# A change to a kernel

A Trainium2 kernel in Tile. Each change is traced through the code before it is run; then its result is given, and at the end why.

## The inputs

From the reference program:

~~~python
D_MODEL = 1024
BATCH = 1
SEQ = 512
DEPTH = 2
GRID_W = 64
CTX_LEN = 256
NA_HEAD_DIM = 64
NA_HEADS = (D_MODEL // 2) // NA_HEAD_DIM
NA_WIDTH = NA_HEADS * NA_HEAD_DIM
NA_KH = 8
NA_KW = 16
ML_HEAD_DIM = 128
ML_HEADS = (D_MODEL // 2) // ML_HEAD_DIM
ML_WIDTH = ML_HEADS * ML_HEAD_DIM
ML_CHUNK = 128
ML_GATE_CAP = 15.0
AB_IN_WIDTH = 3 * NA_WIDTH + 4 * ML_WIDTH + 4 * ML_HEADS
RW_HEAD_DIM = 64
RW_HEADS = D_MODEL // RW_HEAD_DIM
RW_DECAY_LORA = 64
RW_AAA_LORA = 64
RW_GATE_LORA = 160
RW_GN_EPS = 64e-5
D_FF = 4 * D_MODEL
ROPE_BASE = 10000.0
NORM_EPS = 1e-6
DEPTH_2 = 1
GLA_HEADS = 4
GLA_DK = 64
GLA_DV = 128
GLA_KEY = GLA_HEADS * GLA_DK
GLA_VAL = GLA_HEADS * GLA_DV
GLA_RANK = 16
GLA_CHUNK = 64
GATE_NORMALIZER = 16.0
POOL_WINDOWS = (2, 4, 8, 16)
POOL_GROUPS = 4
POOL_CH = 128
POOL_WIDTH = POOL_GROUPS * POOL_CH
N_BRANCHES = 2
N_EXPERTS = 16
D_EXPERT = 1024
EC_CAPACITY = 2
EPS = 1e-6
CTX_COLS = (GLA_KEY, GLA_VAL, GLA_RANK, GLA_RANK)
def setup_inputs(seed=0):
    out = dict(first_inputs(seed))
    for name, value in second_inputs(seed + 1).items():
        if name != "x":
            out[name + "_2"] = value
    return out
def setup_inputs(seed=0):
    import zlib
    import numpy as np
    out = dict(_drawn_inputs(seed))
    spreads = {}
    factors = {'na_q_norm': 8.0,
     'na_k_norm': 8.0,
     'na_rpb': 8.0,
     'ml_head_norm': 8.0,
     'rw_w1': 8.0,
     'rw_w2': 8.0,
     'rw_a0': 7.735,
     'rw_lnx_w': 6.684,
     'rw_lnx_b': 8.0,
     'ctx_2': 5.042,
     'c_ctx_2': 6.586,
     'ada_b_2': 3.948,
     'norm1_g_2': 8.0,
     'norm2_g_2': 8.0,
     'b_decay_2': 8.0,
     'gla_norm_g_2': 8.0,
     'pool_scale_2': 3.976,
     'final_norm_g_2': 2.858}
    for name, (base, spread) in spreads.items():
        noise = np.random.default_rng([zlib.crc32(name.encode()), seed]).standard_normal(out[name].shape)
        drawn = base * np.exp(spread * noise) if base else spread * noise
        out[name] = jnp.asarray(drawn.astype(out[name].dtype))
    for name, factor in factors.items():
        out[name] = (out[name] * factor).astype(out[name].dtype)
    return out
~~~

## The kernel

This version passes the check below. Parts that the changes do not touch are left out, as marked.

~~~python
import math
from contextlib import ExitStack
from functools import partial
import numpy as np
import concourse.bass as bass
import concourse.tile as tile
from concourse import mybir
F32 = mybir.dt.float32
F32R = mybir.dt.float32r
F16 = mybir.dt.float16
BF = mybir.dt.bfloat16
AF = mybir.ActivationFunctionType
ALU = mybir.AluOpType
AX = mybir.AxisListType
PSUM = bass.MemoryType.PSUM
T = 512
TC = 256
TT = T + TC
D = 1024
KD = D // 128
# ... lines 21 to 41 left out
        self.parts, self.at, self.n = [], {}, 0
# ... lines 43 to 46 left out
        self.at[name] = (self.n, self.n + a.shape[1])
# ... lines 48 to 82 left out
def constants_rw():
# ... lines 84 to 86 left out
    up, low = t[None, :] > q[:, None], t[None, :] < q[:, None]
# ... lines 88 to 177 left out
def layout(v):
# ... lines 179 to 194 left out
    for i, n in enumerate("rkv"):
        o["rw_" + n] = chunk_w(v["rw_w_rkv"][0][i])
    for n in ("w1", "a1"):
# ... lines 198 to 203 left out
    o["rw_g2"] = np.stack([g2[:128], np.concatenate([g2[128:]] * 3 + [np.zeros((32, D), g2.dtype)])])
    o["rw_o"] = chunk_w(v["rw_w_o"][0])
    o["ada2"] = np.ascontiguousarray(v["ada_w_2"][0].T).reshape(48, 128, D)
    c = np.stack([v["c"][0], v["c_ctx"], v["c_2"][0], v["c_ctx_2"]]).reshape(2, 2, 1, D).transpose(0, 2, 1, 3)
    o["cond"] = np.ascontiguousarray(np.broadcast_to(c, (2, 128, 2, D)))
# ... lines 209 to 221 left out
    for n in ("gate", "up", "down"):
        o["e_" + n] = chunk_e(v[f"w_{n}_e_2"][0])
    o["slots"] = np.ascontiguousarray(np.broadcast_to(np.arange(T, dtype=np.float32), (128, T)))
    for i in range(2):
        o[f"mlp1_{i}"] = chunk_w(v["mlp_w1"][i])
# ... lines 227 to 232 stand in the diff
AB_ORDER = """
d00 d01 d02 p00 d10 p01 p02 d11 p03 a0a a0b a0c a0d a0e a0f d12 a0g a0h a0i d20 a0j p10 d21 a0k a0l p11 d22
p12 g p13 a1a a1b a1c a1d d30 a1e a1f a1g p20 a1h a1i d31 a1j p21 a1k p22 a1l p23 a2a a2b a2c a2d a2e a2f a2g
a2h a2i a2j d32 a2k m00 p30 m01 p31 p32 a2l m02 p33 a3a a3b a3c a3d m03 a3e a3f a3g a3h a3i a3j a3k a3l m10 h0
# ... lines 237 to 240 left out
class Kern:
    def __init__(self, ctx, tc, ins, at, taps=None):
        self.tc, self.nc, self.i, self.taps = tc, tc.nc, ins, taps or {}
        self.cat, self.pat, self.cabt, self.crwt, self.crwh, self.cb2t = at
        self.n = 0
        self.tb = 6
        e = ctx.enter_context
        self.const = e(tc.tile_pool(name="const", bufs=1, reuse_waits="tile"))
# ... lines 249 to 251 left out
        self.small = e(tc.tile_pool(name="small", bufs=2, reuse_waits="tile"))
        nc = self.nc
        nca, npa = ins["consts"].shape[1], ins["params"].shape[1]
        self.P = self.const.tile([128, npa], F32, name="params")
        nc.sync.dma_start(self.P, ins["params"])
        self.C = self.const.tile([128, nca], F32, name="consts")
        nc.scalar.dma_start(self.C, ins["consts"])
# ... lines 259 to 265 left out
        self.ada = {}
    def open_w(self):
# ... lines 268 to 271 left out
        self.ps = e(tc.tile_pool(name=self.uid("ps"), bufs=4, space=PSUM, reuse_waits="tile"))
        self.acc = e(tc.tile_pool(name=self.uid("acc"), bufs=2, space=PSUM, reuse_waits="tile"))
    def open_x(self, width):
        tc = self.tc
        self.xw = width
        self.xst, self.wts = ExitStack(), ExitStack()
        if width:
            self.xp = self.xst.enter_context(tc.tile_pool(name=self.uid("xp"), bufs=KD, side="right", reuse_waits="tile"))
        self.wraw = self.wts.enter_context(tc.tile_pool(name=self.uid("wraw"), bufs=3, side="right", reuse_waits="tile"))
        self.wspl = self.wts.enter_context(tc.tile_pool(name=self.uid("wspl"), bufs=2, side="right", reuse_waits="tile"))
    def close_x(self):
        self.wts.close()
        self.xst.close()
    def close_w(self):
        self.close_x()
        self.wst.close()
    def xtile(self, name):
        return self.xp.tile([128, self.xw], F32, tag="x", name=self.uid(name))
    def load_x(self, eng):
        self.x = [self.xtile("x") for k in range(KD)]
        for k in range(KD):
            eng.dma_start(self.x[k], self.i["xT"][k])
# ... lines 294 to 299 left out
    def uid(self, s):
        self.n += 1
        return f"{s}_{self.n}"
# ... lines 303 to 305 left out
            self.nc.sync.dma_start(o if idx is None else o[idx], ap)
    def bank(self, name="b"):
        return self.ps.tile([128, 512], F32, tag="ps", name=self.uid(name))
# ... lines 309 to 316 stand in the diff
        sl = self.const.tile([128, 4, 8], F32, name="silu_c")
        nc.scalar.activation(sl, src, AF.Silu)
        self.cc = self.const.tile([128, 8, 32], F32, name="cc")
# ... lines 320 to 322 left out
    def ada_param(self, j, pool, wtile):
        nc = self.nc
        out = self.ada[0, j] = self.const.tile([128, 8, 2], F32, name=f"ada0_{j}")
        b = self.p("ada_b0")[:, 8 * j:8 * j + 8]
        r = {}
        def products(h, i):
            if i == 0:
                r[h] = pool.tile([128, 512], F32, tag="adar", name=self.uid("adar"), bufs=2)
            pr = self.wide("adar")[:, :512]
# ... lines 332 to 342 left out
        def columns(h):
# ... lines 344 to 348 left out
            nc.vector.scalar_tensor_tensor(o, o, 1.0 if j in (1, 4) else 0.0,
                                           b[:, 4 * h:4 * h + 4, None].to_broadcast([128, 4, 2]),
                                           op0=ALU.add, op1=ALU.add)
        return [[partial(products, h, 0), partial(products, h, 1), partial(columns, h)] for h in range(2)]
    def ada_side(self, layer, pool):
        nc = self.nc
        cb = pool.tile([128, 2, D], F32, name="condb", bufs=1)
        nc.sync.dma_start(cb, self.i["cond"][layer - 1])
        nc.scalar.activation(cb, cb, AF.Silu)
        bias = self.p("ada_b_20" if layer == 2 else f"ada_b{layer}")
        def step(j, f):
            n = 2 if j < 2 else 1
            if f == 0:
                self.ada[layer, j] = self.const.tile([128, 8, 2], F32, name=f"ada{layer}_{j}")
            out = self.ada[layer, j]
            w = pool.tile([128, D], F32, tag="wside", name=self.uid("wside"), bufs=2)
            nc.sync.dma_start(w, self.i[f"ada{layer}"][8 * j + f])
            for q in range(n):
                o = pool.tile([128, D], F32, tag="side", name=self.uid("side"), bufs=1)
                nc.vector.scalar_tensor_tensor(o, w, 1.0, cb[:, q, :], op0=ALU.mult, op1=ALU.mult, accum_out=out[:, f, q:q + 1])
            if f == 7:
                nc.vector.scalar_tensor_tensor(out[:, :, :n], out[:, :, :n], 1.0 if j in (1, 4) else 0.0,
                                               bias[:, 8 * j:8 * j + 8, None].to_broadcast([128, 8, n]),
                                               op0=ALU.add, op1=ALU.add)
        return [lambda j=j, f=f: step(j, f) for j in (1, 0, 2, 4, 3, 5) for f in range(8)]
    def split(self, src, hi, lo, eng=None):
        nc = self.nc
        nc.scalar.activation(hi, src, AF.Copy)
        (eng or nc.vector).tensor_tensor(lo, src, hi.bitcast(F32), op=ALU.subtract)
    def load_w(self, src, n):
        nc = self.nc
        w = self.wraw.tile([128, n], F32, tag="wraw", name=self.uid("w"))
        nc.sync.dma_start(w, src)
        h = self.wspl.tile([128, n], F32R, tag="wh", name=self.uid("wh"))
        l = self.wspl.tile([128, n], F32R, tag="wl", name=self.uid("wl"))
        self.split(w, h, l, nc.gpsimd)
        return h, l
    def dense(self, ps, w, act, parts, k0=0, first=True, last=True):
        nc = self.nc
        h, l = w
        nk = h.shape[1] // 128
# ... lines 390 to 397 stand in the diff
        n = srcs[0].shape[1]
        ws = ws or [self.load_w(src, n) for src in srcs]
        ps = [self.wide(name) for _ in srcs]
        for k in range(n // 128):
            for p, w in zip(ps, ws):
                self.dense(p, [t[:, 128 * k:128 * k + 128] for t in w], act, parts, k0=k, first=(k == 0), last=(k == n // 128 - 1))
        return ps
    def rstd_cols(self, ss, n, scale, nrows=128):
        nc = self.nc
        v = self.small.tile([128, 8], F32, tag="rs_v", name=self.uid("rsv"))[:nrows, :n]
        y = self.small.tile([128, 8], F32, tag="rs_y", name=self.uid("rsy"))[:nrows, :n]
        nc.vector.tensor_scalar(v, ss, scale, 1e-6, op0=ALU.mult, op1=ALU.add)
        self.rsqrt(y, v, self.small.tile([128, 12], F32, tag="rs_t", name=self.uid("rst"))[:nrows, :n], cols=True)
        return y
    def rsqrt(self, y, v, t, cols=False):
# ... lines 413 to 416 left out
        else:
            nc.scalar.activation(t, v, AF.Ln)
            nc.scalar.activation(y, t, AF.Exp, scale=-0.5)
# ... lines 420 to 423 left out
    def squares_add(self, acc, x, k, parts, tmp, eng=None):
        lo, hi = parts[0][0], parts[-1][1]
        if k == 0:
            self.nc.scalar.activation(acc[:, lo:hi], x[:, lo:hi], AF.Square)
            self.nc.scalar.activation(self.warm, acc[:, :1], AF.Sqrt)
            return
        sq = tmp("sq")
        self.nc.scalar.activation(sq[:, lo:hi], x[:, lo:hi], AF.Square)
        eng = self.nc.vector if eng is None or k == KD - 1 else eng
        eng.tensor_tensor(acc[:, lo:hi], acc[:, lo:hi], sq[:, lo:hi], op=ALU.add)
    def rstd_tokens(self, acc, parts):
        nc = self.nc
        pc, t = self.bank("ssc"), 0
        for a, b in parts:
            for c in range(a, b, 128):
                nc.tensor.matmul(pc[:, 2 * t:2 * t + 2], acc[:, c:c + 128], self.ones[:, :2], start=True, stop=True)
                t += 1
        return self.rstd_cols(pc[:, 0:2 * t:2], t, 1.0 / D)
    def rstd_banks(self, y, parts):
        out, t = [], 0
        for a, b in parts:
            r = self.bank("rstd")[:, :b - a]
            for c in range(0, b - a, 128):
                self.nc.tensor.transpose(r[:, c:c + 128], y[:, t:t + 1].to_broadcast([128, 128]), self.ident)
                t += 1
            out.append(r)
        return out
    def modulate(self, tiles, sh, sc1, parts, pool):
        nc = self.nc
        r = self.rstd_banks(self.y, parts)
        out = []
        for k in range(KD):
            t = pool.tile([128, TT], F32, tag="tmp", name=self.uid("modt"), bufs=self.tb)
            h = pool.tile([128, TT], F32R, tag="ah", name=self.uid("ah"), bufs=KD)
            l = pool.tile([128, TT], F32R, tag="al", name=self.uid("al"), bufs=KD)
            for q, (a, b) in enumerate(parts):
                nc.vector.scalar_tensor_tensor(t[:, a:b], tiles[k][:, a:b], sc1[:, k, q:q + 1], r[q],
                                               op0=ALU.mult, op1=ALU.mult)
                nc.scalar.activation(h[:, a:b], t[:, a:b], AF.Identity, bias=sh[:, k, q:q + 1])
                nc.vector.scalar_tensor_tensor(l[:, a:b], t[:, a:b], sh[:, k, q:q + 1], h[:, a:b].bitcast(F32),
# ... lines 464 to 469 stand in the diff
                                                op0=ALU.mult, op1=ALU.add)
    def mlp(self, layer, parts):
        nc, tc = self.nc, self.tc
        lo, hi = parts[0][0], parts[-1][1]
        sh, sc, gt = (self.ada[layer, j] for j in (3, 4, 5))
        with tc.tile_pool(name=f"mlp{layer}", bufs=2, reuse_waits="tile") as pool:
            side = self.ada_side(layer + 1, pool)
# ... lines 477 to 497 stand in the diff
                    if side:
                        side.pop(0)()
                return hid
            if layer == 1:
                for k in range(KD):
                    nc.sync.dma_start(self.x[k][:, T:], self.i["ctx2T"][k])
            for g in range(4):
                hid = up(g)
                if g == 3:
                    acc = tmp("acc")
                for f in range(KD):
                    w = self.load_w(w2[g, f], 1024)
                    ps = self.wide("dn")
                    self.dense(ps, w, hid, parts)
                    self.residual(self.x[f], ps, gt, f, parts)
                    if g == 3:
                        self.squares_add(acc, self.x[f], f, PARTS, tmp, nc.gpsimd)
                    if side:
# ... lines 516 to 521 stand in the diff
            def sqt(name):
                return pool.tile([128, TT], F32, tag="sq", name=self.uid(name), bufs=2)
            acc = pool.tile([128, TT], F32, name="acc", bufs=1)
            for k in range(KD):
                self.squares_add(acc, self.x[k], k, PARTS, sqt)
            self.y = self.rstd_tokens(acc, PARTS)
# ... lines 528 to 534 left out
                if late:
                    late()
                b()
                late = c
# ... lines 539 to 545 stand in the diff
            self.CB = {n: cab[:, a:b] for n, (a, b) in self.cabt.items()}
            qs8 = cp.tile([128, 1], F32, name="qn8")
            nc.vector.tensor_scalar(qs8, self.p("qn"), 0.125, None, op0=ALU.mult)
            act = self.modulate(self.x, self.ada[0, 0], self.ada[0, 1], PARTS, pool)
            def wside():
                return self.wraw.tile([128, 1024], F32, tag="wraw", name=self.uid("wada"))
            side = []
            for j in (2, 4, 3, 5):
                (a, b, c), (d, e, f) = self.ada_param(j, pool, wside)
                side += [a, b, partial(in_turn, d, c), e, f]
            cat = [self.xtile("cat") for f in range(8)]
            wi = self.i["ab_in"]
            first = dict(zip((0, 4), self.dense_pair("pqkv", [wi[0], wi[4]], act, PARTS)))
            def proj(f, name):
                if f in first:
                    return first.pop(f)
                ps = self.wide(name)
                self.dense(ps, self.load_w(wi[f], 1024), act, PARTS)
                if side and f != 8:
                    side.pop(0)()
# ... lines 566 to 568 left out
            def tmp(name):
                return pool.tile([128, TT], F32, tag="tmp", name=self.uid(name), bufs=6)
# ... lines 571 to 575 left out
            def gates():
                t = [num("gt").rearrange("p c t -> p (c t)")[:, :TT] for _ in range(4)]
                two = kw("gt").rearrange("p d c t -> p d (c t)")
                self.ml_gates(proj(28, "pg"), cp, t + [two[:, 0, :], two[:, 1, :]])
            def na_proj(f):
                st = {}
                def dense(g):
                    ps = proj(4 * g + f, "pqkv")
                    if g == 2:
                        vf = st["v"] = tmp("vf")
                        nc.scalar.activation(vf[:, :T].rearrange("p (c r) -> p r c", r=8),
                                             ps[:, :T].rearrange("p (r c) -> p r c", r=8), AF.Copy)
                        nc.scalar.activation(vf[:, T:], ps[:, T:], AF.Copy)
                        return
                    raw = pj("qk")
                    nc.vector.tensor_copy(raw[:, :T].rearrange("p (c r) -> p r c", r=8),
                                          ps[:, :T].rearrange("p (r c) -> p r c", r=8))
                    nc.scalar.activation(raw[:, T:], ps[:, T:], AF.Copy)
                    sq = tmp("sq")
                    nc.scalar.activation(sq, raw, AF.Square)
                    st[g] = (raw, sq)
# ... lines 597 to 606 left out
                def scale(g):
# ... lines 608 to 650 left out
            def na_attn(f):
                q, k, vt = na.pop(f)
                bias = []
# ... lines 654 to 696 left out
            def ml_proj(h):
                st = {}
                def qk(j):
                    ps = proj(12 + 4 * j + h, "pml")
                    raw = st[j] = pj("qkraw")
                    scale = 1.0 if j == 0 else 128.0 ** -0.5
# ... lines 703 to 709 left out
                def values():
# ... lines 711 to 728 left out
                    for s0, ns in ((0, 4), (4, 2)):
# ... lines 730 to 733 left out
                        nc.scalar.activation(vt[:, s0:s0 + ns, :128],
                                             pt[:, :128 * ns].rearrange("p (s d) -> p s d", d=128), AF.Copy)
# ... lines 736 to 748 left out
            for f in range(4):
                for n, l in zip("dpm", (*na_proj(f), ml_proj(f))):
                    steps.update({f"{n}{f}{i}": step for i, step in enumerate(l)})
            attn, ends = {}, {}
            def run(t):
# ... lines 754 to 760 left out
                elif t[0] == "h":
                    ends[f] = self.ml_head(f, ml.pop(f), num, tmp, cat[4 + f])
                elif t[0] == "e":
                    ends[f]()
                elif t[0] == "s":
                    for step in side[:]:
                        step()
                else:
                    steps[t]()
            for t in AB_ORDER.split():
# ... lines 771 to 791 stand in the diff
        gi, lf, b, m = (t[:64] for t in tiles[2:])
        nc.sync.dma_start(rst, self.i["c_rst"])
        gb = cp.tile([128, 1], F32, name="gb15")
        nc.vector.tensor_scalar(gb, self.p("gateb"), 1.0 / 15, None, op0=ALU.mult)
        nc.scalar.activation(th, ps, AF.Tanh, scale=1.0 / 15, bias=gb)
        nc.vector.tensor_scalar(gi, th[:64], 15.0, None, op0=ALU.mult)
        nc.scalar.activation(lf, th[64:], AF.Exp, scale=-15.0)
        nc.scalar.activation(lf, lf, AF.Ln, bias=1.0)
# ... lines 800 to 811 left out
        nc.vector.tensor_tensor(u[:64], b, m, op=ALU.subtract)
        nc.vector.tensor_tensor(gi, gi, b, op=ALU.subtract)
# ... lines 814 to 822 left out
        nc.vector.tensor_tensor(wi.rearrange("p (c t) -> p c t", t=128), u[:64].rearrange("p (c t) -> p c t", t=128),
                                ms[:, :, None].to_broadcast([64, 6, 128]), op=ALU.add)
        nc.scalar.activation(wi, wi, AF.Exp)
        nc.scalar.activation(m, m, AF.Exp, scale=-1.0)
# ... lines 827 to 833 left out
        for name, src in (("u", u[:64]), ("cv", gi), ("wi", wi), ("em", m), ("ws", b)):
# ... lines 835 to 842 left out
        for d, last in ((0, 127), (1, 0)):
# ... lines 844 to 846 left out
    def ml_head(self, h, qkv, ntile, tmp, out):
# ... lines 848 to 865 left out
        for c0, n in (seg[1], seg[0]):
            lo, w = 128 * c0, 128 * n
# ... lines 868 to 878 left out
        st = [None, None]
# ... lines 880 to 905 left out
        ss = self.small.tile([128, 8], F32, tag="hss", name=self.uid("hss"))
# ... lines 907 to 922 left out
        def finish():
            for c0, n in seg:
                lo, w = 128 * c0, 128 * n
# ... lines 926 to 931 left out
    def rw_mixer(self):
        nc, tc = self.nc, self.tc
        sh, sc, gt = (self.ada[1, j] for j in (0, 1, 2))
        LAT = PARTS[:1]
        with ExitStack() as st:
            cp = st.enter_context(tc.tile_pool(name="rw_c", bufs=1, reuse_waits="tile"))
# ... lines 938 to 940 left out
            C = {n: crw[:, a:b] for n, (a, b) in self.crwt.items()}
            crh = cp.tile([128, self.i["c_rwh"].shape[1]], F16, name="crwh")
            nc.sync.dma_start(crh, self.i["c_rwh"])
            H = {n: crh[:, a:b] for n, (a, b) in self.crwh.items()}
# ... lines 945 to 948 left out
            with tc.tile_pool(name="rw1", bufs=2, reuse_waits="tile") as pool:
# ... lines 950 to 953 left out
                def shift(k):
# ... lines 955 to 968 left out
                def tiles(i, parts, out):
                    lo, hi = parts[0][0], parts[-1][1]
# ... lines 971 to 973 left out
                        t = pool.tile([128, TT], F32, tag="tmp", name=self.uid("xs"), bufs=self.tb)
                        h = pool.tile([128, TT], F32R, tag="ah", name=self.uid("xh"), bufs=NX)
                        l = pool.tile([128, TT], F32R, tag="al", name=self.uid("xl"), bufs=NX)
# ... lines 977 to 987 left out
                class Stream:
# ... lines 989 to 991 left out
                    def step(st, n=KD):
                        for _ in range(n):
                            next(st.gen, None)
                        return st.act
# ... lines 996 to 998 left out
                def project(act, w, nf, parts):
                    first = self.dense_pair("rp", [w[0], w[1]], act, parts) if nf > 1 else []
# ... lines 1001 to 1008 left out
                    t = pool.tile([128, TT], F32, tag="tmp", name=self.uid("keep"), bufs=self.tb)
# ... lines 1010 to 1013 left out
                    t = pool.tile([128, TT], F32, tag="tmp", name=self.uid("fac"), bufs=self.tb)
# ... lines 1015 to 1032 left out
                for f, ps in project(act, self.i["rw_k"], KD, PARTS):
                    t = keep("k", f, ps, 0, TT)
                    sq = pool.tile([128, TT], F32, tag="tmp", name=self.uid("sqk"), bufs=self.tb)
# ... lines 1036 to 1064 left out
                for f, ps in project(act, self.i["rw_g1"], 2, LAT):
                    t = pool.tile([128, TT], F32, tag="tmp", name=self.uid("tg"), bufs=self.tb)[:, :T]
# ... lines 1067 to 1069 left out
                    else:
                        nc.scalar.activation(tx[:96], t[:96], AF.Copy)
                        nc.vector.tensor_tensor(tx[32:64], t[32:64], tx[32:64].bitcast(F32), op=ALU.subtract)
                g2 = self.load_w(self.i["rw_g2"][0], D)
                w = self.wraw.tile([128, D], F32, tag="wraw", name=self.uid("w"))
                nc.sync.dma_start(w, self.i["rw_g2"][1])
                gx = self.wspl.tile([128, D], F32R, tag="wh", name=self.uid("wh"))
                nc.scalar.activation(gx[:96], w[:96], AF.Copy)
                nc.vector.tensor_tensor(gx[64:96], w[64:96], gx[64:96].bitcast(F32), op=ALU.subtract)
                for f in range(KD):
                    pg = self.bank("g")
                    c = slice(128 * f, 128 * f + 128)
                    for n, (w, t) in enumerate(((g2[0], th), (g2[0], tl), (g2[1], th), (gx[:96], tx[:96]))):
# ... lines 1083 to 1085 left out
            with ExitStack() as s2:
                pool = s2.enter_context(tc.tile_pool(name="rw2", bufs=2, reuse_waits="tile"))
                self.ps = s2.enter_context(tc.tile_pool(name="ps2", bufs=1, space=PSUM, reuse_waits="tile"))
                self.rw_scan(pool, C, H, spill, (tw, ta, ends))
            self.open_w()
            with tc.tile_pool(name="rw3", bufs=2, reuse_waits="tile") as pool:
# ... lines 1092 to 1094 left out
                ws = [self.load_w(wo[f], 1024) for f in range(2)]
                for k in range(KD):
# ... lines 1097 to 1103 left out
                    self.split(t, h, l)
                    act.append((h, l))
                for k in range(KD):
                    nc.sync.dma_start(self.x[k][:, :T], spill["x"][k][:, :T])
# ... lines 1108 to 1114 stand in the diff
                    else:
# ... lines 1116 to 1123 stand in the diff
        keep = {KD - 2: ends[0], KD - 1: ends[1]}
        def diag(n, c=12, dt=F32):
            t = pool.tile([128, c, 2, 64], dt, name=n, bufs=1)
            nc.gpsimd.memset(t, 0.0)
            return t
        per = dict(
            half=pool.tile([128, 6, 8], F32, name="half", bufs=1),
            bt=diag("bd"), kt=[diag(f"kd{i}") for i in range(3)],
            ak=[diag(f"ak{i}", 4) for i in range(NAK)], at=[diag(f"ad{i}", 4) for i in range(NAK)],
            vx=[diag(f"vx{i}", 4) for i in range(6)], td=[diag(f"td{i}") for i in range(NTD)],
            hi=[diag(f"hi{i}", dt=F16) for i in range(2)], zb=[diag(f"zb{i}", dt=F16) for i in range(2)], lo=diag("lo", dt=F16),
            V=[pool.tile([128, 13, 64], F16, name=f"V{l}", bufs=1) for l in range(1, 6)],
            C=C, H=H, tw=tw, ta=ta, pool=pool, n=0)
        half = per["half"]
        for j, n in enumerate(("w00", "w01", "a00", "a01", "k_a")):
# ... lines 1139 to 1144 left out
        for t in per["V"]:
            nc.vector.tensor_copy(t, H["eye2"][:, None, :].to_broadcast([128, 13, 64]))
# ... lines 1147 to 1174 left out
        def chain(hd, dirs, yb):
# ... lines 1176 to 1181 left out
            for n in range(12):
                ps = self.pbank("c") if n > 1 else None
                for z in range(2):
                    c, last = order[z][n], order[z][n - 1]
# ... lines 1186 to 1194 left out
                for z in range(2):
                    c, last = order[z][n], order[z][n - 1]
# ... lines 1197 to 1205 left out
        def readout(hd, yb):
# ... lines 1207 to 1214 left out
            sq = role("sq", T)
# ... lines 1216 to 1236 left out
        heads, sts, outs, ys = {}, {}, {}, {}
# ... lines 1238 to 1262 left out
    def rw_pre(self, j, hd, per):
# ... lines 1264 to 1281 left out
        step = slice(None, None, 1 if z == 0 else -1)
        nc.vector.tensor_tensor_scan(cs[:, step], H["rst"], sg[:, step], 0.0, op0=ALU.mult, op1=ALU.add)
        nc.scalar.activation(sg, cs, AF.Exp, scale=0.5 * EC)
        nc.scalar.activation(cs, cs, AF.Exp, scale=-0.5 * EC)
# ... lines 1286 to 1328 left out
        st.update(ar=ar, bt=bt, kt=kt, pc=pc, vx=hd["vx"])
    def rw_gram(self, st, per):
        nc, pool = self.nc, per["pool"]
        z, ar, bt = st["z"], st["ar"], st["bt"]
        C, H, lo = (per[n] for n in ("C", "H", "lo"))
        hi, zb = per["hi"][st["j"] % 2], per["zb"][st["j"] % 2]
# ... lines 1335 to 1368 left out
    def rw_inverse(self, st, per):
        nc, pool = self.nc, per["pool"]
        H, lo, V = (per[n] for n in ("H", "lo", "V"))
        hi, zb = per["hi"][st["j"] % 2], per["zb"][st["j"] % 2]
# ... lines 1373 to 1391 left out
        for l in range(1, 6):
# ... lines 1393 to 1395 left out
            def parts(t, x):
# ... lines 1397 to 1430 left out
                nc.tensor.matmul(o, H["id"], H["eye2"], start=False, stop=True)
# ... lines 1432 to 1436 left out
                nc.tensor.matmul(o, H["id"], X[:, c, :], start=False, stop=True)
# ... lines 1438 to 1443 left out
    def rw_out(self, st, per, yb):
        nc, pool = self.nc, per["pool"]
        z, ar, kt, ba, td, pc = (st[n] for n in ("z", "ar", "kt", "ba", "td", "pc"))
        C = per["C"]
# ... lines 1448 to 1458 left out
        KB, AQ, bh, ak, at = {}, {}, {}, {}, {}
        def wide(a):
            return 128 if a < 8 else 64
# ... lines 1462 to 1557 left out
    def second_block(self, out):
        with ExitStack() as st:
            pool = st.enter_context(self.tc.tile_pool(name="rt", bufs=1, reuse_waits="tile"))
# ... lines 1561 to 1564 left out
    def expert_tiles(self, st, name, n):
        pool = st.enter_context(self.tc.tile_pool(name=name, bufs=1, reuse_waits="tile"))
        self.ew += [pool.tile([128, 4, 512], F32, name=f"{name}{i}") for i in range(n)]
    def expert_loads(self):
        n = 0
        for p in range(8):
            for name in ("gate", "up", "down"):
                for hf in range(2):
                    if (p, name, hf) == (7, "down", 1):
                        break
                    for kq in range(2):
                        for h in range(2):
                            src = self.i["e_" + name][2 * p + h, hf, kq]
# ... lines 1578 to 1583 left out
        for c in range(2):
            for j, w in enumerate(ws):
                src = self.i["e_down"][14 + j % 2, 1, j // 2].rearrange("p (k n) -> p k n", k=4)
# ... lines 1587 to 1594 left out
    def router(self, pool, dram):
        nc = self.nc
        sh, sc = self.ada[2, 3], self.ada[2, 4]
# ... lines 1598 to 1619 left out
    def route(self, pl, tmp):
# ... lines 1621 to 1629 left out
        def wide(a):
            return a.to_broadcast([128, 4, 16])
# ... lines 1632 to 1646 left out
    def b2_mixer(self, outer):
# ... lines 1648 to 1650 left out
        LAT = PARTS[:1]
        sh, sc, gt = (self.ada[2, j] for j in (0, 1, 2))
        with ExitStack() as st:
# ... lines 1654 to 1656 left out
            cp = left.enter_context(tc.tile_pool(name="b2_c", bufs=1, reuse_waits="tile"))
            cb = cp.tile([128, self.i["c_b2"].shape[1]], F32, name="cb2")
            nc.sync.dma_start(cb, self.i["c_b2"])
            C = {n: cb[:, a:b] for n, (a, b) in self.cb2t.items()}
# ... lines 1661 to 1666 left out
            pool = left.enter_context(tc.tile_pool(name="b2", bufs=2, reuse_waits="tile"))
            right = ExitStack()
            wide = right.enter_context(tc.tile_pool(name="b2w", bufs=2, side="right", reuse_waits="tile"))
# ... lines 1670 to 1677 left out
            first = dict(enumerate(self.dense_pair("p2", [wi[0], wi[1]], act, PARTS)))
# ... lines 1679 to 1689 left out
            def mm():
                return wide.tile([128, TT], F32, tag="tmp", name=self.uid("mm"), bufs=3)[:, :T]
# ... lines 1692 to 1739 left out
            late = st.enter_context(tc.tile_pool(name="b2l", bufs=2, side="right", reuse_waits="tile"))
            def halves(src):
                l = late.tile([128, T], F32R, tag="al", name=self.uid("l2"), bufs=KD)
                h = late.tile([128, T], F32R, tag="ah", name=self.uid("h2"), bufs=KD)
                self.split(src, h, l)
                return h, l
            def tmp(name):
                return late.tile([128, T], F32, tag="tmp", name=self.uid(name), bufs=3)
# ... lines 1748 to 1752 left out
            xl = outer.enter_context(tc.tile_pool(name="xl", bufs=KD, reuse_waits="tile"))
# ... lines 1754 to 1774 left out
            acc = late.tile([128, T], F32, name="acc", bufs=1)
# ... lines 1776 to 1789 left out
    def pool_group(self, g, u, C, pool):
        nc = self.nc
        W = 64 + 16
# ... lines 1793 to 1798 left out
        lo, hi = 0, W
        for i in range(g + 1):
            n = buf("bx")
            n3 = n.rearrange("p (r c) -> p r c", r=8)
            if i == 0:
                nc.vector.tensor_tensor(n3[:, :, 1:W], b3[:, :, :W - 1], b3[:, :, 1:W], op=ALU.add)
                lo, hi = 1, W
            else:
# ... lines 1807 to 1809 left out
                lo, hi = lo + d, hi - d
# ... lines 1811 to 1816 left out
        lo, hi = 0, 16
        for i in range(min(g + 1, 3)):
            n = rbuf()
            if i == 0:
                nc.vector.tensor_tensor(n[:, 1:16], o[:, :15], o[:, 1:16], op=ALU.add)
                lo = 1
            else:
                d = 1 << (i - 1)
                nc.vector.tensor_tensor(n[:, lo + d:hi - d], o[:, lo:hi - 2 * d], o[:, lo + 2 * d:hi], op=ALU.add)
                lo, hi = lo + d, hi - d
# ... lines 1827 to 1833 left out
    def gla_pair(self, f, q, k, vt, rr, sg, C, wd, pool, e):
# ... lines 1835 to 1839 left out
        st = {}
        def decays(z):
# ... lines 1842 to 1854 left out
            step = slice(None, None, 1 if z == 0 else -1)
            nc.vector.tensor_tensor_scan(cs[:, step], C["rst"], ls[:, step], 0.0,
                                         op0=ALU.mult, op1=ALU.add)
            mid, last = (31, 63) if z == 0 else (32, 0)
# ... lines 1859 to 1921 left out
        def gated():
            ot = st["ot"]
            sq = pool.tile([128, 8, 128], F32, tag="boxr", name=self.uid("osq"), bufs=2)
            nc.scalar.activation(sq, ot, AF.Square)
            ss = self.small.tile([128, 8], F32, tag="gss", name=self.uid("gss"))
# ... lines 1927 to 1938 left out
    def moe(self):
        nc, tc = self.nc, self.tc
        LAT = PARTS[:1]
        sh, gt, sc1, aff = self.ada[2, 3], self.ada[2, 5], self.sc2, self.aff
        self.close_x()
        with ExitStack() as st:
            cp = st.enter_context(tc.tile_pool(name="moe_c", bufs=1, reuse_waits="tile"))
            pool = st.enter_context(tc.tile_pool(name="moe", bufs=1, reuse_waits="tile"))
            self.expert_tiles(st, "ewm", NEW[2])
            once = ExitStack()
            op = once.enter_context(tc.tile_pool(name="ewo", bufs=1, reuse_waits="tile"))
# ... lines 1950 to 1969 left out
            first = cp.tile([16, 64], F32, name="first")
# ... lines 1971 to 1997 left out
            def tmp(name):
                self.odd = not self.odd
                return (tok("ea") if self.odd else tok("xg", n=D + 1, p=pool))[:, :T]
# ... lines 2001 to 2014 left out
                t = self.acc.tile([128, 2, 512], F32, tag="acc", name=self.uid(name))
                return [t[:, 0, :], t[:, 1, :]]
            for p in range(8):
# ... lines 2018 to 2024 left out
                for hf in range(2):
                    matmuls(xT, pg, hf)
                    if p == hf == 0:
                        once.close()
                        later = st.enter_context(tc.tile_pool(name="moel", bufs=1, reuse_waits="tile"))
# ... lines 2030 to 2043 left out
                if p == 7:
                    acc = tok("sqa", n=T)
# ... lines 2046 to 2062 left out
    def final(self, out):
        nc, tc = self.nc, self.tc
        with tc.tile_pool(name="fin", bufs=2, reuse_waits="tile") as pool:
# ... lines 2066 to 2072 left out
    for step in steps:
        step()
def program(tc, ins, out, at, taps=None):
# ... lines 2076 to 2091 left out
    ins = {n: nc.dram_tensor(n, a.shape, mybir.dt.from_np(a.dtype), kind="ExternalInput").ap()
           for n, a in arrays.items()}
# ... lines 2094 to 2099 left out
~~~

## The check

Each version is built for the chip and then run in the instruction-level simulator with its race detector on. The run must end, and the outputs must be finite and agree with the reference within bounds. A version can fail by a data race, a semaphore race, a deadlock, NaN or inf, wrong values, a read of memory that it has not written, or a refusal by the build. The simulator fills memory that was never written with NaN and refuses most reads of bytes that still belong to an earlier tile. Tile gives a tile its slot at its first write; tiles of one tag take their slots in the order in which the code first writes them, while other ready work may be reordered; a deadlock over slots is found when the kernel is built.

## Change 1, to the kernel above

~~~diff
--- before.py
+++ after.py
@@ -227,6 +227,7 @@
         o[f"mlp2_{i}"] = chunk_w2(v["mlp_w2"][i], 8)
     return o
 PARTS = ((0, T), (T, TT))
+SHIFTED = {1: ((0, T // 2), (T // 2, T + 2, T)), 2: ((0, T), (T, TT + 2))}
 NTD = 2
 FILL = (2, 2, 2, 2, 2, 2, 2, 2, 2, 2, 2, 2, 2, 2)
 NAK = 1
@@ -309,8 +310,8 @@
     def pbank(self, tag, bufs=1):
         tag = dict(c='b').get(tag, tag)
         return self.ps.tile([128, 512], F32, tag=tag, name=self.uid(tag), bufs=dict(b=2,d=3).get(tag, bufs))
-    def wide(self, name="a"):
-        return self.acc.tile([128, TT], F32, tag="acc", name=self.uid(name))
+    def wide(self, name="a", n=TT):
+        return self.acc.tile([128, n], F32, tag="acc", name=self.uid(name))
     def cond(self):
         nc = self.nc
         src = self.p("cond").rearrange("p (c k) -> p c k", c=4)
@@ -390,8 +391,9 @@
         for k in range(nk):
             ah, al = act[k0 + k]
             for q, (ww, aa) in enumerate(((h, ah), (h, al), (l, ah))):
-                for a, b in parts:
-                    nc.tensor.matmul(ps[:, a:b], ww[:, 128 * k:128 * k + 128], aa[:, a:b],
+                for a, b, *at in parts:
+                    at = at[0] if at else a
+                    nc.tensor.matmul(ps[:, at:at + b - a], ww[:, 128 * k:128 * k + 128], aa[:, a:b],
                                      start=(first and k == 0 and q == 0),
                                      stop=(last and k == nk - 1 and q == 2))
     def dense_pair(self, name, srcs, act, parts, ws=None):
@@ -464,6 +466,23 @@
                                                op0=ALU.add, op1=ALU.subtract)
             out.append((h, l))
         return out
+    def open_scaled(self):
+        self.ast = ExitStack()
+        self.actp = self.ast.enter_context(self.tc.tile_pool(name=self.uid("act"), bufs=KD, side="right", reuse_waits="tile"))
+        self.act = []
+    def scaled(self, layer, k, parts):
+        nc = self.nc
+        sh, sc = self.ada[layer, 3], self.ada[layer, 4]
+        n, x = parts[-1][1], self.x[k]
+        h, l = (self.actp.tile([128, n + 2], F32R, tag=tag, name=self.uid(tag)) for tag in ("ah", "al"))
+        c = sh[:, k, :] if len(parts) == 2 else sh[:, k, 0:1].to_broadcast([128, 2])
+        nc.scalar.activation(h[:, n:], c, AF.Copy)
+        nc.vector.tensor_tensor(l[:, n:], c, h[:, n:].bitcast(F32), op=ALU.subtract)
+        for q, (a, b) in enumerate(parts):
+            nc.scalar.activation(h[:, a:b], x[:, a:b], AF.Copy, scale=sc[:, k, q:q + 1])
+            nc.vector.scalar_tensor_tensor(l[:, a:b], x[:, a:b], sc[:, k, q:q + 1], h[:, a:b].bitcast(F32),
+                                           op0=ALU.mult, op1=ALU.subtract)
+        self.act.append((h, l))
     def residual(self, x, ps, gt, f, parts):
         for q, (a, b) in enumerate(parts):
             self.nc.vector.scalar_tensor_tensor(x[:, a:b], ps[:, a:b], gt[:, f, q:q + 1], x[:, a:b],
@@ -477,21 +496,43 @@
             self.tb = 5
             def tmp(name):
                 return pool.tile([128, TT], F32, tag="tmp", name=self.uid(name), bufs=self.tb)
-            act = self.modulate(self.x, sh, sc, parts, pool)
             w1, w2 = self.i[f"mlp1_{layer}"], self.i[f"mlp2_{layer}"]
-            first = self.dense_pair("up", [w1[0], w1[1]], act, parts)
+            np_ = len(parts)
+            rn = pool.tile([128, TT], F32, name="rn", bufs=1)
+            def norm_cols():
+                self.y = self.rstd_tokens(self.ss, parts)
+            def norm_rows():
+                for (a, b), r in zip(parts, self.rstd_banks(self.y, parts)):
+                    nc.scalar.activation(rn[:, a:b], r, AF.Copy)
+            between = {(0, 4): norm_cols, (1, 1): norm_rows}
+            def shifted(f):
+                ps = self.wide("up", TT + 2)
+                w = self.load_w(w1[f], 1024)
+                for k in range(0, KD, 2) if f < 2 else (0,):
+                    n = 2 if f < 2 else KD
+                    self.dense(ps, [t[:, 128 * k:128 * (k + n)] for t in w], self.act, SHIFTED[np_], k0=k,
+                               first=(k == 0), last=(k + n == KD))
+                    if (f, k // 2) in between:
+                        between[f, k // 2]()
+                return ps
+            def relu(ps, u):
+                b = self.small.tile([128, 2], F32, tag="shift", name=self.uid("shift"), bufs=4)
+                nc.vector.tensor_copy(b, ps[:, TT:TT + 2])
+                if np_ == 2:
+                    nc.vector.tensor_tensor(u, ps[:, :TT], rn, op=ALU.mult)
+                else:
+                    for p, a in ((0, 0), (T, T // 2)):
+                        nc.vector.tensor_tensor(u[:, a:a + T // 2], ps[:, p:p + T // 2], rn[:, a:a + T // 2], op=ALU.mult)
+                for q, (p, e) in enumerate(parts):
+                    nc.scalar.activation(u[:, p:e], u[:, p:e], AF.Relu, bias=b[:, q:q + 1])
             def up(g):
                 hid = []
                 for f in range(8 * g, 8 * g + 8):
-                    if first:
-                        ps = first.pop(0)
-                    else:
-                        ps = self.wide("up")
-                        self.dense(ps, self.load_w(w1[f], 1024), act, parts)
+                    ps = shifted(f)
                     u = pool.tile([128, TT], F32, tag="tmp", name=self.uid("u"), bufs=self.tb)
                     h = pool.tile([128, TT], F32R, tag="hh", name=self.uid("hh"), bufs=10)
                     l = pool.tile([128, TT], F32R, tag="hl", name=self.uid("hl"), bufs=10)
-                    nc.scalar.activation(u[:, lo:hi], ps[:, lo:hi], AF.Relu)
+                    relu(ps, u)
                     nc.vector.tensor_tensor(u[:, lo:hi], u[:, lo:hi], u[:, lo:hi], op=ALU.mult)
                     self.split(u[:, lo:hi], h[:, lo:hi], l[:, lo:hi])
                     hid.append((h, l))
@@ -516,6 +557,7 @@
                         side.pop(0)()
             self.y = self.rstd_tokens(acc, PARTS)
             self.tb = 6
+        self.ast.close()
     def ab_mixer(self):
         nc, tc = self.nc, self.tc
         with tc.tile_pool(name="ab_s", bufs=2, reuse_waits="tile") as pool:
@@ -539,7 +581,8 @@
             late()
         with ExitStack() as st:
             cp = st.enter_context(tc.tile_pool(name="ab_c", bufs=1, reuse_waits="tile"))
-            pool = self.abp = st.enter_context(tc.tile_pool(name="ab", bufs=2, reuse_waits="tile"))
+            heads = ExitStack()
+            pool = self.abp = heads.enter_context(tc.tile_pool(name="ab", bufs=2, reuse_waits="tile"))
             nab = self.i["c_ab"].shape[1]
             cab = cp.tile([128, nab], F32, name="cab")
             nc.sync.dma_start(cab, self.i["c_ab"])
@@ -771,21 +814,26 @@
                 run(t)
             for f in range(8):
                 self.tap("cat", cat[f], f)
+            heads.close()
+            pool = st.enter_context(tc.tile_pool(name="abo", bufs=KD, reuse_waits="tile"))
+            def tmp(name):
+                return pool.tile([128, TT], F32, tag="tmp", name=self.uid(name), bufs=6)
             act2 = []
             for f in range(8):
-                h = pool.tile([128, TT], F32R, tag="ah", name=self.uid("ch"), bufs=KD)
-                l = pool.tile([128, TT], F32R, tag="al", name=self.uid("cl"), bufs=KD)
+                h = pool.tile([128, TT], F32R, tag="ah", name=self.uid("ch"))
+                l = pool.tile([128, TT], F32R, tag="al", name=self.uid("cl"))
                 self.split(cat[f], h, l)
                 act2.append((h, l))
             self.load_x(nc.sync)
             wo = self.i["ab_out"]
-            acc = tmp("acc")
+            self.open_scaled()
+            acc = self.ss = self.actp.tile([128, TT], F32, name="ssq", bufs=1)
             for f in range(KD):
                 ps = self.wide("po")
                 self.dense(ps, self.load_w(wo[f], 1024), act2, PARTS)
                 self.residual(self.x[f], ps, self.ada[0, 2], f, PARTS)
+                self.scaled(0, f, PARTS)
                 self.squares_add(acc, self.x[f], f, PARTS, tmp, nc.gpsimd)
-            self.y = self.rstd_tokens(acc, PARTS)
     def ml_gates(self, ps, cp, tiles):
         nc = self.nc
         rst, th = tiles[:2]
@@ -1108,7 +1156,8 @@
                 def tmp(name):
                     return pool.tile([128, T], F32, tag="sq", name=self.uid(name), bufs=2)
                 first = self.dense_pair("ro", [wo[0], wo[1]], act, LAT, ws)
-                acc = pool.tile([128, T], F32, name="acc", bufs=1)
+                self.open_scaled()
+                acc = self.ss = self.actp.tile([128, TT], F32, name="ssq2", bufs=1)
                 for f in range(KD):
                     if first:
                         ps = first.pop(0)
@@ -1116,8 +1165,8 @@
                         ps = self.wide("ro")
                         self.dense(ps, self.load_w(wo[f], 1024), act, LAT)
                     self.residual(self.x[f], ps, gt, f, LAT)
+                    self.scaled(1, f, LAT)
                     self.squares_add(acc, self.x[f], f, LAT, tmp, nc.gpsimd)
-                self.y = self.rstd_tokens(acc, LAT)
     def rw_scan(self, pool, C, H, spill, small):
         nc = self.nc
         tw, ta, ends = small
~~~

### Trace

**1. The hunks, in order.**
- `SHIFTED`: column ranges for one part (three-element entry with a destination) and for two parts.
- `wide(name, n=TT)`: the `acc` PSUM tile can be 770 columns wide.
- `dense`: entries may carry a PSUM destination `at`.
- `open_scaled`/`scaled`: new right-side pool, tags `ah`/`al`, eight tiles each of n+2 F32R columns, plus `self.act`.
- `mlp`: `modulate` and `dense_pair` removed; `rn`, `norm_cols`, `norm_rows`, `between`, `shifted` and `relu` added; `up` calls them.
- `mlp` end: `self.ast.close()`.
- `ab_mixer`: pool `ab` now closes early through `heads`; new pool `abo`; sum of squares in `self.ss`; the final `rstd_tokens` removed.
- `rw_mixer`: the same, with `ssq2`; the final `rstd_tokens` removed.

**2. PSUM shapes.** A tile of 770 fp32 columns takes 3080 bytes, hence two 2 KiB banks, as 768 columns (3072 bytes) did. Two `acc` buffers take 4 banks and `ps` takes 4, so 8 in all. For `SHIFTED[2]`, entry `(0, 512)` fills bank 0 and `(512, 770)` writes 258 columns at 512..770 in bank 1. For `SHIFTED[1]`, `(0, 256)` writes 0..256 and `(256, 514, 512)` writes 258 columns at 512..770. Does any matmul cross a bank? The Trainium skill's PSUM page limits one output to one bank, and none does. Closed by `ps[:, at:at + b - a]`.

**3. Accumulation flags.** In `shifted(0)`, k is 0, 2, 4, 6 with n = 2. `first` holds only at k = 0 and `last` only at 6 + 2 == KD. Inside `dense`, `start=(first and k == 0 and q == 0)` gives one start per part, and each part has its own bank, so no start clears another part's bits. For f ≥ 2, one call with n = 8 has both flags. Closed.

**4. Algebra and columns.** `scaled` holds sc·x in columns 0..n and the shift in n..n+2. The product therefore gives W·(sc·x) and, at 768..770, W·sh. `relu` takes `ps[:, TT:TT + 2]` as bias and multiplies the rest by `rn`. For two parts, c is `sh[:, k, :]`, one column per part. For one part, positions 512..768 hold tokens 256..512, which the pair `(T, T // 2)` reads back correctly. The identity holds if `rn` holds the token norms when `relu` runs.

**5. Parameters read by `scaled`.** In layer 0, `self.ada[0, 4]` and `self.ada[0, 3]` come from the `side` list, for j in (2, 4, 3, 5). The `s` token runs what remains, though the printed part of `AB_ORDER` does not show its place. In layer 1, `ada_side` yields 6·8 = 48 steps. The layer 0 loops offer 32 pops in `up` and up to 32 after `dn`, so all are emitted. For j ≥ 2 only column 0 is written, and one-part `scaled` reads only `sh[:, k, 0:1]` and q = 0. Closed.

**6. Where is the norm computed now?** The lines `self.y = self.rstd_tokens(acc, PARTS)` and `self.y = self.rstd_tokens(acc, LAT)` are gone from the two mixers. Their replacement is `norm_cols`, reached only through `between = {(0, 4): norm_cols, (1, 1): norm_rows}` and the test `if (f, k // 2) in between`. For f = 0, k runs over `range(0, KD, 2)`, that is 0, 2, 4, 6, so k // 2 is 0, 1, 2, 3. Can (0, 4) be met? It would need k = 8, which the range excludes. For f ≥ 2 the keys are (f, 0) only. So `norm_cols` never runs, and `self.ss` is accumulated but not turned into `self.y`. When `norm_rows` runs, `self.y` still comes from an earlier norm: in layer 0, the one before the first `modulate`. This alone makes the factors wrong.

**7. Is `rn` written before it is read?** The only writer is `nc.scalar.activation(rn[:, a:b], r, AF.Copy)` in `norm_rows`, called at key (1, 1), that is inside `shifted(1)` after k = 2. The loop in `up(0)` runs as follows.
- f = 8·0 = 0: `ps = shifted(f)` tests keys (0, 0) to (0, 3), none in `between`. Then `u`, `h`, `l` are made and `relu(ps, u)` is called.
- In that call, np_ is 2 for layer 0 if the mixer's `PARTS` is passed (the caller is left out). The line `nc.vector.tensor_tensor(u, ps[:, :TT], rn, op=ALU.mult)` reads all 768 columns of `rn`. With np_ = 1 the other branch reads `rn` too.
- f = 1: `shifted(1)` reaches k = 2, key (1, 1), and only now emits the write of `rn`.

Could the scheduler move the write ahead of the read? Dependencies follow the order in which the code issues accesses, so the later write is ordered after the earlier read, and the read has no writer to wait for. `rn` is made inside `mlp` by `pool.tile([128, TT], F32, name="rn", bufs=1)`, so no earlier code writes it under that name. The first VectorE product of the first MLP thus reads bytes nobody has written as `rn`. The removed `dense_pair` computed two products before any `relu`; the new loop finishes feature 0 first.

**8. What that read meets.** The slot of `rn` is given at its first write, which comes after this read. Its bytes are either never written, hence NaN, or still belong to an earlier tile, which the simulator refuses. The builder might object earlier to a read of a tile without a slot, but no printed line shows such a check. If a scheduler were to wait for the slot, read and write would block each other; that is not shown either.

**9. Remaining places.** `tensor_tensor` in `relu` has one PSUM input, the permitted number, and `rn` is in SBUF. The `shift` tile is written by `tensor_copy` before its use as bias. In `rw_mixer` only 0..512 of `ssq2` is written, and `parts` of length one would read only that. `heads.close()` releases `ab` above `cp` on the left side in stack order; the new `tmp` shadows the old one before the later uses. Whether a left-out line still uses `self.abp` after that is not visible. The space total cannot be formed from the printed parts.

**10. Forecast.** Two faults are certain on every schedule: the unreachable key (0, 4), which leaves a stale `self.y`, and the read of `rn` at f = 0 ahead of its only write at f = 1. The second is met first, before any output is compared. The expected failure is a read of unwritten memory; a refusal or a slot cycle at build time is the less likely form.

Verdict before the run: it reads memory that it has not written, or goes out of bounds (chance of passing: 2 in 100).

### Result

The version read memory that it had not written, or went out of bounds.

~~~text
RuntimeError: Attempt to read data for sbuf tensor rn_5150 (id: 650) accessed memory that's potentially conflicting with
  - ch_914_4547 (line 823, 
~~~

## Trying a fix

Steps 6 and 7 found it: `rn_5150` is read on bytes once held by `ch_914_4547` (the message is cut at its line 823) because key (1, 1) comes late, and key (0, 4) never. Both keys must fall within feature 0, columns before rows; the table alone can supply that.

~~~diff
--- before.py
+++ after.py
@@ -505,5 +505,5 @@
                 for (a, b), r in zip(parts, self.rstd_banks(self.y, parts)):
                     nc.scalar.activation(rn[:, a:b], r, AF.Copy)
-            between = {(0, 4): norm_cols, (1, 1): norm_rows}
+            between = {(0, 1): norm_cols, (0, 3): norm_rows}
             def shifted(f):
                 ps = self.wide("up", TT + 2)
~~~

`shifted(0)` now meets both keys and returns only after `rn` is written, so the first `relu` reads fresh norms in either layer. The norm takes one `ps` bank and then one per part, within four buffers, while the open product stays in `acc` banks. The space total is unchanged and the build already passed. What remains is a fault in left-out callers or in the new algebra that the early stop hid. Chance of passing: 85 in 100.

The patched version passed the check.

The run confirms that the two new keys remove the refused read and that the outputs agree with the reference; the patched version was not run on a chip. It is a cure. The refused read came from the late key (1, 1) alone; the key (0, 4), which is never met, left `self.y` stale and had no part in that read. The transposes of `norm_rows` are now issued before the products of feature 1, not among them. The split of feature 1 by `if f < 2` then serves no key, and `f < 1` would do there. No run tested either key alone.

## Why change 1 failed

A tile must be written, in the order in which the code issues its accesses, before its first read; a write issued later is ordered after that read and cannot supply it. This comes from the code and the message. The message does not print the reading instruction, but only `relu` reads `rn`, and its first call is issued before the write. Before the change, `modulate` used the norm before any product was formed, so no `relu` could come ahead of it.

The second rule is that a hook runs only at a key which its loop produces.

On a chip (not run) the code would scale the first product by leftover bytes, giving wrong values.

The trace in hindsight. Step 7 decided the reported failure, and it holds; step 6 holds too, for a second fault that the message does not report. Step 1 says too much with "the same" for `rw_mixer`: that hunk closes no pool early and opens no `abo`. Recounted: 770 columns are 3080 bytes, two banks; k // 2 runs 0 to 3; the side steps are 6·8 = 48 against 64 pops. The result settles step 8's doubts: the build neither refused nor found a slot cycle, and the bytes were in conflict with an earlier tile. The stale `self.y` of step 6 was hidden by the refused read, and no run shows it alone. Steps 5, 7 and 9 leaned on left-out lines for the place of `s`, the `parts` passed and the use of `self.abp`; the patched version passed without a change at any of them.

To carry over. When a computation is hooked into a loop by keys, list the keys the loop actually produces, and check that the hook which writes a shared tile is issued before the tile's first consumer.
